# A change to a kernel

A Trainium2 kernel in raw Bass. Each change is traced through the code before it is run; then its result is given, and at the end why.

## The inputs

From the reference program:

~~~python
D_MODEL = 2048
BATCH = 1
SEQ = 256
DEPTH = 1
ML_HEADS = 8
ML_QK_DIM = D_MODEL // 2 // ML_HEADS
ML_V_DIM = D_MODEL // ML_HEADS
ML_QK_WIDTH = ML_HEADS * ML_QK_DIM
ML_WIDTH = ML_HEADS * ML_V_DIM
GATE_SOFTCAP = 15.0
DN_HEADS = 16
DN_HEAD_DIM = D_MODEL // DN_HEADS
DN_WIDTH = DN_HEADS * DN_HEAD_DIM
CONV_WIDTH = 4
CHUNK = 64
NORM_EPS = 1e-6
IN_SIZES = (ML_QK_WIDTH, ML_QK_WIDTH, ML_WIDTH, ML_WIDTH, ML_WIDTH, ML_HEADS, ML_HEADS,
            3 * DN_WIDTH, DN_WIDTH, DN_HEADS, DN_HEADS,
            D_MODEL, D_MODEL)
IN_DIM = sum(IN_SIZES)
OUT_DIM = ML_WIDTH + DN_WIDTH
GRID_W = 64
CTX_LEN = 256
MIX_WIDTH = D_MODEL
DA_HEADS = 8
DA_QK_DIM = 64
DA_V_DIM = 2 * DA_QK_DIM
DA_WIDTH = DA_HEADS * DA_V_DIM
NA_HEADS = 8
NA_HEAD_DIM = 128
NA_WIDTH = NA_HEADS * NA_HEAD_DIM
NA_WIN_ROWS = 8
NA_WIN_COLS = 16
Q_BLOCK = 128
ROPE_BASE = 10000.0
SUBLN_EPS = 1e-5
IN_COLS = 4 * DA_WIDTH + 4 * NA_WIDTH
NA_OFF = 4 * DA_WIDTH
_drawn_inputs = setup_inputs
def setup_inputs(seed=0):
    out = dict(first_inputs(seed))
    for name, value in second_inputs(seed + 1).items():
        if name != "x":
            out[name + "_2"] = value
    return out
def setup_inputs(seed=0):
    import zlib
    import numpy as np
    out = dict(_drawn_inputs(seed))
    spreads = {}
    factors = {'ml_i_bias': 8.0,
     'ml_norm_w': 8.0,
     'dn_norm_w': 4.661,
     'norm_g_2': 8.0,
     'b_mod_2': 4.325,
     'lam_q1_2': 64.0,
     'lam_k1_2': 64.0,
     'lam_q2_2': 6.157,
     'lam_k2_2': 5.509,
     'subln_g_2': 36.472,
     'rpb_2': 8.0,
     'final_g_2': 8.449}
    for name, (base, spread) in spreads.items():
        noise = np.random.default_rng([zlib.crc32(name.encode()), seed]).standard_normal(out[name].shape)
        drawn = base * np.exp(spread * noise) if base else spread * noise
        out[name] = __import__('jax').numpy.asarray(drawn.astype(out[name].dtype))
    for name, factor in factors.items():
        out[name] = (out[name] * factor).astype(out[name].dtype)
    return out
~~~

## The kernel

This version passes the check below. Parts that the changes do not touch are left out, as marked.

~~~python
from collections import namedtuple
from contextlib import ExitStack
import concourse.bass as bass
from concourse import mybir
F32 = mybir.dt.float32
F32R = mybir.dt.float32r
ALU = mybir.AluOpType
ACT = mybir.ActivationFunctionType
AX = mybir.AxisListType.X
T = 256
D = 2048
KT = D // 128
NEG = -1.0e30
KB = 1024
NW, MLW, NG, CV, CC, BM, DNW, SUB, CONV, VCOLS = 0, 16, 32, 48, 64, 80, 128, 129, 130, 322
NR, NH, AHEAD = 5, 5, 3
Unit = namedtuple("Unit", "kind n w row col mode src")
def unit_table():
    t = []
    for n in range(4):
        for kind in range(3):
            t.append(Unit("qkv", 3 * n + kind, "w_in", 0, 8208 + 2048 * kind + 512 * n, "ch", "u"))
# ... lines 23 to 59 left out
def end(kind, n):
    return LAST[NUMBER[kind, n]]
class Steps:
    def __init__(self, sem, steps):
        self.sem, self.place, self.count = sem, {s: i for i, s in enumerate(steps)}, 0
        assert len(self.place) == len(steps)
    def at(self, step, k=0):
        return self.sem, k * len(self.place) + self.place[step] + 1
    def inc(self, step, k=0):
        self.count += 1
        assert self.at(step, k)[1] == self.count, (step, k, self.count)
        return self.sem, 1
def timetable():
    plan = {s: [] for s in range(-1, NS)}
    def steps(stage, first, count, rate=1.0):
        for k in range(count):
            plan[first + int(k / rate)].append(stage)
    steps("u", -1, 3, 100)
    steps("u", 0, 5)
    steps("gates", 5, 13, 1.0)
    steps("cond", 60, 2)
# ... lines 81 to 87 stand in the diff
        for i in range(8):
            steps("mod", 128 + 18 * g + 2 * i, 1)
        steps("mod", 128 + 18 * g + 17, 1)
    for half in range(2):
        steps(("ml", half), end("mlv", 2 * half + 1) + 1, 7)
    steps("ha", end("mlz", 3) + 2, 8, 1.2)
    steps("lam", end("mlz", 3) + 10, 3)
    steps("ctx", end("ga", 3), 1)
    steps("ctx", end("ga", 3) + 6, 3)
    steps("ctx", end("ga", 3) + 9, 9)
    for n in range(4):
        steps(("yae", n), end("ya", n), 5)
    steps("h1", end("ya", 3) + 5, 12)
    steps("hx", end("ya", 3) + 18, 9)
    for k, (kind, m) in enumerate((("kaX", 0), ("kaX", 1), ("qa", 0), ("qa", 1))):
        steps(("rope", k), end(kind, m) + 1, 1)
    steps("atta", end("qa", 1) + 2, 19, 0.5)
    steps("attb", end("qb", 1) + 1, 18, 0.75)
    steps("oa", end("sa", 1) + 2, 4)
    steps("ob", end("sb", 1) + 1, 5)
# ... lines 108 to 114 stand in the diff
            next(stages[name], None)
def hybrid_program(nc, A, out):
    with ExitStack() as ctx:
        def sb(name, shape, dt=F32):
            return ctx.enter_context(nc.sbuf_tensor(name, shape, dt))
        def overlay(nbytes, *alts):
# ... lines 121 to 131 left out
            ctx.enter_context(nc.sbuf_tensor("region_" + alts[0][0][0], [128, nbytes // 4], F32))
# ... lines 133 to 148 left out
        colG = sb("colG", [128, 2, 16])
# ... lines 150 to 160 left out
        rs = sb("rs", [128, 4])
# ... lines 162 to 170 left out
        U = overlay(32 * KB,
                    [("uH", [128, KT, T], F32R), ("uL", [128, KT, T], F32R)],
                    [("kTaX", [128, 8, T], F32), ("vaX", [128, 2, 1024], F32),
                     ("kTbX", [128, 8, T], F32), ("vbX", [128, 2, 1024], F32)],
                    [("oaH", [128, 8, T], F32R), ("oaL", [128, 8, T], F32R),
                     ("obH", [128, 8, T], F32R), ("obL", [128, 8, T], F32R)])
# ... lines 177 to 186 stand in the diff
                    [pad("p9", 31), ("s_junk", [128, D], F32)],
                    [pad("p1", 64), ("xin", [128, 2, D], F32)],
                    [("hH", [128, KT, T], F32R), ("hL", [128, KT, T], F32R), pad("p2", 16),
                     ("thb", [128, 2, 512], F32), ("tmp", [128, 2, 512], F32), pad("p3", 8),
# ... lines 191 to 199 left out
                     ("kTbC", [128, 8, T], F32), ("vbC", [128, 2, 1024], F32)],
                    [pad("p6", 48), ("OB2", [128, 2, 1024], F32), ("SGb", [128, 2, 1024], F32),
                     ("xhat", [128, 2, D], F32)],
# ... lines 203 to 208 stand in the diff
                    [("E1", [128, 512], F32), ("E2", [128, 512], F32), ("att", [128, 2, 512], F32),
                     ("aT", [128, 2, 512], F32), ("bias", [128, 4, 256], F32)],
                    [("fg", [128, D], F32), ("gmat", [128, 2, 128], F32)])
        uH, uL, hH, hL = U["uH"], U["uL"], R["hH"], R["hL"]
# ... lines 213 to 219 stand in the diff
        hres, tha = R["hres"], R["tha"]
        OA, qT2, kTaC, vaC, kTbC, vbC = (R[n] for n in ("OA", "qT2", "kTaC", "vaC", "kTbC", "vbC"))
        OB2, SGb, xhat = R["OB2"], R["SGb"], R["xhat"]
        hfin, res, growb = R["hfin"], R["res"], R["growb"]
# ... lines 224 to 238 stand in the diff
        x_rows = A["x"].rearrange("b (t p) d -> p (b t) d", p=128)
        out_rows = out.rearrange("b (t p) d -> p (b t) d", p=128)
        rpb = A["rpb_by_offset"]
# ... lines 242 to 250 left out
        def sem(name):
            return ctx.enter_context(nc.semaphore(name))
        def steps(name, *names):
            return Steps(sem(name), names)
        x_in = [sem(f"x_in{n}") for n in range(4)]
        ident_in, vcol_in, rb_in, wsm_in = (sem(n + "_in") for n in ("ident", "vcol", "rb", "wsm"))
        mask_in, unit_in, perm_in, cos_in, sin_in, nmask_in, lam_in = (
            sem(n + "_in") for n in ("mask", "unit", "perm", "cos", "sin", "nmask", "lam"))
        raw_in = [sem(f"raw_in{b}") for b in range(NR)]
        wm_in = [sem(f"wm_in{b}") for b in range(2)]
        bias_in = [sem(f"bias_in{b}") for b in range(4)]
        cin_in, x2_in, fw_in, fg_in, h1_in = (sem(n + "_in") for n in ("cin", "x2", "fw", "fg", "h1"))
        spilled = [sem(f"spilled{i}") for i in range(2)]
        stored = [sem(f"stored{n}") for n in range(4)]
# ... lines 265 to 271 left out
        TU, THB, THA, TCTX, THX, TOA, TOB = 0, 8, 16, 24, 32, 40, 44
# ... lines 273 to 322 left out
        IG, FG, EG, BG, AG = slice(0, 8), slice(32, 40), slice(64, 72), slice(64, 80), slice(96, 112)
# ... lines 324 to 327 left out
        g_dve = steps("g_dve", "L0", "L1", "rb", "s", "sa", "ma", "b1", "b2", "be", "mb", "mq", "mc", "ms", "mr", "mp", "mo",
                      "f", "B", "sp", "na", "g", "rowG", "a", "M", "rowM", "x", "colA", "colEn", "colG")
        rows_out = sem("rows_out")
# ... lines 331 to 334 left out
        def gates_pe(e, bank):
# ... lines 336 to 353 left out
            e.wait_ge(*g_act.at("E"))
# ... lines 355 to 360 left out
        def gates_act(e):
            e.wait_ge(wsm_in, 16)
            e.wait_ge(*zero.at("H"))
            for k in range(2):
                e.activation(spread(wsH, k), dense(wsm, k), ACT.Copy).then_inc(*g_act.inc(f"H{k}"))
# ... lines 366 to 370 left out
            e.activation(rw[BG, GB_, :], SB[0][BG, 0:256], ACT.Copy).then_inc(*g_act.inc("gb"))
            e.wait_ge(*g_act.at("t"))
            e.activation(rw[FG, IP, :], rw[IG, TT, :], ACT.Copy, scale=15.0).then_inc(*g_act.inc("ip"))
# ... lines 374 to 391 left out
            e.activation(rw[EG, QQ, :], rw[FG, BB, :], ACT.Exp, scale=-1.0).then_inc(*g_act.inc("E"))
            yield
        def gates_dve(e):
# ... lines 395 to 441 left out
            e.tensor_tensor_scan(out=rw[FG, BB, :], data0=rw[FG, FF, :], data1=rw[FG, FF, :], initial=0.0, op0=add,
                                 op1=ALU.bypass).then_inc(*g_dve.inc("B"))
# ... lines 444 to 468 left out
            e.tensor_copy(colG[:, :, :], s3[:, :, AG]).then_inc(*g_dve.inc("colG"))
            yield
        def gates_pool(e):
            for _ in range(10):
                yield
            e.wait_ge(*g_dve.at("rowM"))
# ... lines 475 to 480 stand in the diff
            e.wait_ge(*says.at("inv"))
            e.tensor_tensor(w, o, o, mul).then_inc(*says.inc("w2"))
# ... lines 483 to 488 left out
        def norm_act(e):
# ... lines 490 to 500 left out
            e.activation(st[:, 4:6], rs[:, 0:2], ACT.Sqrt).then_inc(*nx_act.inc("sqrt"))
            e.wait_ge(*nx_dve.at("rstd"))
            e.activation(xin[:, 1, :], xin[:, 1, :], ACT.Copy, scale=st[:, 5:6]).then_inc(*nx_act.inc("x1"))
        def norm_dve(e):
# ... lines 505 to 507 left out
            e.tensor_scalar(rs[:, 0:2], st[:, 4:6], 1.0 / D, 1e-6, mul, add).then_inc(*nx_dve.inc("var"))
            newton_dve(e, nx_dve, st[:, 4:6], rs[:, 0:2], rs[:, 2:4], nx_act.at("sqrt"))
# ... lines 510 to 523 left out
            e.tensor_tensor(csil[:, :], csil[:, :], vcol[:, CV:CV + 32], mul).then_inc(*cond_dve.inc("s"))
            yield
        cv_act = steps("cv_act", "y", "t")
# ... lines 527 to 538 stand in the diff
        def conv_act(e, r):
            n, kind = divmod(r, 3)
            banks = GB[2 * (r % 2):2 * (r % 2) + 2]
            y, th = yth[:, 0], yth[:, 1]
            e.wait_ge(*slot.at("mm", end("qkv", r)))
# ... lines 544 to 551 left out
            for _ in range(4):
# ... lines 553 to 556 left out
            if kind < 2:
# ... lines 558 to 561 left out
                e.activation(sq[:, :, :], taken(kind, n), ACT.Square).then_inc(*l2_act.inc("sq", m))
# ... lines 563 to 565 left out
                for b in range(2):
                    e.activation(sq[:, 2 * b:2 * b + 2, :], SB[2 + b][:, :], ACT.Ln,
                                 bias=eps[:, 0:1]).then_inc(*l2_act.inc(f"ln{b}", m))
                e.wait_ge(*l2_act.at("ln1", m))
                e.activation(sq[:, :, :], sq[:, :, :], ACT.Exp, scale=-0.5).then_inc(*l2_act.inc("ex", m))
                yield
        def conv_dve(e, r):
# ... lines 573 to 587 left out
            if n and kind < 2:
                e.wait_ge(*qd_dve.at("p3", n - 1))
            elif n:
                e.wait_ge(*qd_pe.at("tv1", n - 1))
# ... lines 592 to 594 left out
        def conv_pe(e, bank, r):
            n, kind = divmod(r, 3)
            if kind < 2:
                m = 2 * n + kind
                for _ in range(7):
                    yield
                e.wait_ge(*l2_act.at("sq", m))
                for b in range(2):
                    claim(e, bank, 2 + b, l2_act.at(f"ln{b}", m))
                    t = e.matmul(SB[2 + b][:, :], ones[:, :], sq[:, 2 * b:2 * b + 2, :], start=True, stop=True,
# ... lines 605 to 607 left out
        def conv_pool(e, r):
            n, kind = divmod(r, 3)
            if kind < 2:
                m = 2 * n + kind
                for _ in range(8):
                    yield
                e.wait_ge(*l2_act.at("ex", m))
                e.tensor_tensor(taken(kind, n), taken(kind, n), sq[:, :, :], mul).then_inc(*l2_pool.inc("n", m))
                yield
# ... lines 617 to 623 stand in the diff
                for h in range(4):
                    m = e.transpose(SB[i][:, 128 * h:128 * h + 128], vv[:, h, 128 * i:128 * i + 128], ident[:, :])
                m.then_inc(*qd_pe.inc(f"tv{i}", n))
            yield
            for h in range(4):
# ... lines 629 to 631 left out
                claim(e, bank, a, qd_dve.at(f"p{h}", n))
                claim(e, bank, a + 1, qd_dve.at(f"p{h}", n), qd_dve.at(f"p{h - 2}", n) if h >= 2 else None)
                e.matmul(SB[a][:, :], qk[:, 4 + h, 0:128], qk[:, h::4, :], start=True, stop=True, skip_group_check=True)
                e.matmul(SB[a + 1][:, 0:256], qk[:, 4 + h, 128:256], qk[:, h::4, 128:256], start=True, stop=True,
                         skip_group_check=True).then_inc(*qd_pe.inc(f"k{h}", n))
                if h % 2:
# ... lines 638 to 649 stand in the diff
            e.wait_ge(*qd_act.at("y5", n))
            e.wait_ge(*qd_dve.at("y5", n))
            claim(e, bank, 2, qd_act.at("x5", n))
            claim(e, bank, 3, qd_dve.at("z5", n))
            for m in range(8):
                c = slice(32 * m, 32 * m + 32)
                for B in range(2):
                    s = slice(64 * B + 32, 64 * B + 64)
                    p = e.matmul(SB[2 + B][64 * B:64 * B + 32, c], Y5[s, m, :], XT[s, m, s], start=True, stop=True,
                                 skip_group_check=True)
                p = e.matmul(SB[2][32:64, c], XT[32:64, m, 32:64], Y5[32:64, m, :], start=True, stop=True,
                             skip_group_check=True)
            p.then_inc(*qd_pe.inc("z5", n))
            yield
# ... lines 664 to 670 stand in the diff
            e.wait_ge(*qd_dve.at("y6", n))
            claim(e, bank, 1, qd_dve.at("z6", n))
            claim(e, bank, 2, qd_act.at("z6", n))
            for m in range(8):
                p = e.matmul(SB[1 + m // 4][0:64, 64 * (m % 4):64 * (m % 4) + 64], Y6[64:128, m, :], XT[64:128, m, 64:128],
                             start=True, stop=True, skip_group_check=True)
            p.then_inc(*qd_pe.inc("z6", n))
            yield
# ... lines 679 to 685 stand in the diff
            e.wait_ge(*qd_act.at("W", n))
            claim(e, bank, 1, qd_dve.at("R", n))
            for h in range(4):
                m = e.matmul(SB[1][:, 128 * h:128 * h + 128], NT[:, h, 128:256], W1[:, h, :], start=True, stop=True,
                             skip_group_check=True)
            m.then_inc(*qd_pe.inc("r", n))
            yield
# ... lines 693 to 699 stand in the diff
            for h in range(4):
                m = e.matmul(SB[3][:, 128 * h:128 * h + 128], PT[:, h, 0:128], U1[:, h, :], start=True, stop=True,
                             skip_group_check=True)
            m.then_inc(*qd_pe.inc("o0", n))
            yield
            e.wait_ge(*qd_dve.at("U2", n))
            claim(e, bank, 0, qd_dve.at("o1", n))
            for h in range(4):
                o = SB[0][:, 128 * h:128 * h + 128]
                e.matmul(o, PT[:, h, 128:256], U1[:, h, :], start=True, stop=False, skip_group_check=True)
                m = e.matmul(o, PT[:, h, 256:384], U2[:, h, :], start=False, stop=True, skip_group_check=True)
# ... lines 711 to 717 stand in the diff
                    e.wait_ge(*qd_dve.at("R", n - 1))
# ... lines 719 to 726 stand in the diff
            e.wait_ge(*qd_pe.at("z5", n))
            e.activation(XT[0:32, :, 32:64], SB[2][0:32, 0:256].rearrange("p (m c) -> p m c", m=8),
                         ACT.Copy).then_inc(*qd_act.inc("t5", n))
            e.activation(X[32:64, :, 0:32], SB[2][32:64, 0:256].rearrange("p (m c) -> p m c", m=8),
                         ACT.Copy).then_inc(*qd_act.inc("x5", n))
            yield
            yield
            e.wait_ge(*qd_pe.at("z6", n))
            e.activation(XT[0:64, 4:8, 64:128], SB[2][0:64, 0:256].rearrange("p (m c) -> p m c", m=4),
                         ACT.Copy).then_inc(*qd_act.inc("z6", n))
            yield
            e.wait_ge(*qd_pe.at("w", n))
            e.activation(W1, four(SB[0]), ACT.Copy).then_inc(*qd_act.inc("W", n))
# ... lines 740 to 743 left out
            e.wait_ge(*qd_pe.at("o1", n))
            for i, b in ((0, 3), (1, 0)):
                for h in range(4):
                    c = 512 * n + 128 * h
                    a = e.activation(OB[:, i, c:c + 128], SB[b][:, 128 * h:128 * h + 128], ACT.Square,
                                     accum_out=r[:, i, h:h + 1])
            a.then_inc(*qd_act.inc("q", n))
            e.wait_ge(*qd_act.at("q", n))
            e.activation(r, r, ACT.Ln, scale=1.0 / 128, bias=eps[:, 0:1]).then_inc(*qd_act.inc("ln", n))
            e.wait_ge(*qd_act.at("ln", n))
# ... lines 754 to 760 stand in the diff
            e.wait_ge(rowG_in, 16 * (n + 1))
            for h in range(4):
                v = e.scalar_tensor_tensor(out=E[:, h, 256:384], in0=E[:, h, 128:256],
                                           scalar=colG[:, 1, 4 * n + h:4 * n + h + 1], in1=mask0[:, 0:128], op0=sub, op1=add)
            v.then_inc(*qd_dve.inc("ea", n))
            e.wait_ge(*qd_dve.at("ea", n))
            for h in range(4):
                v = e.scalar_tensor_tensor(out=E[:, h, 0:256], in0=E[:, h, 0:256],
                                           scalar=colG[:, 0, 4 * n + h:4 * n + h + 1], in1=mask0[:, :], op0=sub, op1=add)
            v.then_inc(*qd_dve.inc("eb", n))
            yield
            sc = 128.0 ** -0.5
            for h in range(4):
                a, b = (SB[0], SB[1]) if h % 2 == 0 else (SB[2], SB[3])
                e.wait_ge(*qd_pe.at(f"k{h}", n))
                if h == 0:
                    e.wait_ge(*qd_act.at("E", n))
                nb = [colNB[:, i, 4 * n + h:4 * n + h + 1] for i in range(2)]
                for o, s, c, f in ((PT[:, h, 0:256], a[:, 0:256], sc, E[:, h, 0:256]),
                                   (PT[:, h, 256:384], b[:, 0:128], sc, E[:, h, 256:384]),
                                   (NT[:, h, 0:256], a[:, 256:512], nb[0], E[:, h, 0:256]),
                                   (NT[:, h, 256:384], b[:, 128:256], nb[1], E[:, h, 256:384])):
                    v = e.scalar_tensor_tensor(out=o, in0=s, scalar=c, in1=f, op0=mul, op1=mul)
# ... lines 784 to 795 stand in the diff
            yield
            e.wait_ge(*qd_pe.at("z5", n))
            e.tensor_copy(XT[64:96, :, 96:128],
                          SB[3][64:96, 0:256].rearrange("p (m c) -> p m c", m=8)).then_inc(*qd_dve.inc("z5", n))
            yield
            e.wait_ge(*qd_pe.at("y6", n))
            e.tensor_copy(Y6[64:128, :, :], SB[0][64:128, :]).then_inc(*qd_dve.inc("y6", n))
            yield
            e.wait_ge(*qd_pe.at("z6", n))
            e.tensor_copy(XT[0:64, 0:4, 64:128],
                          SB[1][0:64, 0:256].rearrange("p (m c) -> p m c", m=4)).then_inc(*qd_dve.inc("z6", n))
            yield
            be = [colBe[:, i, 4 * n:4 * n + 4].unsqueeze(2).to_broadcast([128, 4, 128]) for i in range(2)]
            e.wait_ge(*qd_act.at("W", n))
            e.tensor_tensor(U1, four(SB[0]), be[0], mul).then_inc(*qd_dve.inc("U", n))
            yield
            e.wait_ge(*qd_pe.at("r", n))
            e.tensor_tensor(R2, four(SB[1]), vt[:, 1], add).then_inc(*qd_dve.inc("R", n))
            yield
            e.wait_ge(*qd_pe.at("u", n))
            e.tensor_tensor(U2[:, :, :], four(SB[2]), be[1], mul).then_inc(*qd_dve.inc("U2", n))
            yield
            r = st[:, 8:16].rearrange("p (i h) -> p i h", i=2)
            e.wait_ge(*qd_act.at("rs", n))
            for i, b in ((0, 3), (1, 0)):
# ... lines 821 to 845 stand in the diff
                    e.wait_ge(*qd_pool.at(f"a{k - 1}", n))
                e.tensor_tensor(TB[:, 0:J, 0:r], NB[:, k:k + 1, k + 1:32].to_broadcast([128, J, r]),
                                XB[:, 0:J, k:k + 1].to_broadcast([128, J, r]), mul).then_inc(*qd_pool.inc(f"m{k}", n))
# ... lines 849 to 879 stand in the diff
            if n:
                e.wait_ge(*dz_dve.at("b1", n - 1))
# ... lines 882 to 885 left out
        def dnz_dve(e, n, banks):
            e.wait_ge(*qd_dve.at("o1", n))
# ... lines 888 to 893 left out
            for i in range(2):
                s = OB[:, i, 512 * n:512 * n + 512]
# ... lines 896 to 914 left out
        mq_pe, mq_act, mq_dve = steps("mq_pe", "s"), steps("mq_act", "x"), steps("mq_dve", "ea", "e", "p")
        mv_pe, mv_act, mv_dve = steps("mv_pe", "o"), steps("mv_act", "q0", "q1"), steps("mv_dve", "d0", "d1")
        mn_act, mn_dve = steps("mn_act", "ln", "rs"), steps("mn_dve", "ab", "mx", "inv", "s1", "s2", "x", "h0", "h1")
# ... lines 918 to 921 left out
        def ml_copy_act(e, kind, m, banks):
            e.activation(ml_to(kind, m, 0), banks[0][:, :], ACT.Copy).then_inc(*ml_act.inc("c", ML[kind, m]))
# ... lines 924 to 952 left out
        def mlstm_pool(e, hf):
            for k in range(4):
# ... lines 955 to 959 left out
                e.dma_start(Em[:, h % 2, 0:256], rowMd[h:h + 1, :].partition_broadcast(128)).then_inc(rowM_in[h % 2], 16)
                yield
        def mlstm_act(e, hf):
# ... lines 963 to 976 left out
            e.activation(s, s, ACT.Ln, scale=1.0 / 256, bias=eps[:, 0:1]).then_inc(*mn_act.inc("ln", hf))
            e.wait_ge(*mn_act.at("ln", hf))
            e.activation(s, s, ACT.Exp, scale=-0.5).then_inc(*mn_act.inc("rs", hf))
            yield
        def mlstm_dve(e, hf):
            for k in range(5):
# ... lines 983 to 988 left out
                if k < 4:
# ... lines 990 to 992 left out
                    e.scalar_tensor_tensor(out=m[:, 256:384], in0=m[:, 128:256], scalar=colA[:, 1, h:h + 1],
                                           in1=mask0[:, 0:128], op0=add, op1=add).then_inc(*mq_dve.inc("ea", h))
                    e.wait_ge(*mq_dve.at("ea", h))
# ... lines 996 to 1019 left out
            e.wait_ge(*mn_act.at("rs", hf))
# ... lines 1021 to 1023 left out
            for i in range(2):
                hv = hA[:, i, 1024 * hf:1024 * hf + 1024].rearrange("p (h c) -> p h c", h=4)
                e.tensor_tensor(hv, hv, x[:, i, :].unsqueeze(2).to_broadcast([128, 4, 256]),
# ... lines 1027 to 1029 left out
        mo_dve, mz_dve = steps("mo_dve", "o0", "o1"), steps("mz_dve", "a0", "a1", "b0", "b1")
        MG = [(u.kind, u.n) for u in UNITS if u.kind in ("mlo", "mlz")]
        def ml_gate_act(e, kind, n, banks):
# ... lines 1033 to 1035 left out
            else:
                k, m = MG[q - 1]
                e.wait_ge(*(mo_dve.at("o1", m) if k == "mlo" else mz_dve.at("a1", m)))
# ... lines 1039 to 1061 left out
        lam_dve = steps("lam_dve", "p0", "s0", "p1", "s1", "d", "l", "c")
# ... lines 1063 to 1099 left out
        def modulate_pool(e):
# ... lines 1101 to 1104 left out
                e.dma_start(wmr[n % 2][:, :, :],
                            weights["w_mod"][:, 2 * i:2 * i + 2, 512 * g:512 * g + 512]).then_inc(wm_in[n % 2], 16)
            for g in range(12):
# ... lines 1108 to 1113 stand in the diff
                    yield
                yield
        def modulate_dve(e):
# ... lines 1117 to 1140 left out
        def modulate_pe(e, bank):
            for g in range(12):
                for _ in range(8):
# ... lines 1144 to 1152 left out
        cx_act, cx_dve = steps("cx_act", "q0", "q1", "ln", "rs"), steps("cx_dve", "sc1", "scc", "ss", "x0", "x1")
# ... lines 1154 to 1161 left out
        def context_pool(e):
            e.wait_ge(*mod_dve.at("11.c0"))
            e.dma_start(cin[:, :, :], A["ctx_2"].rearrange("b (t p) d -> p (b t) d", p=128)).then_inc(cin_in, 16)
            for _ in range(12):
                yield
            e.wait_ge(*tr_pe.at("t", TCTX + 7))
            e.dma_start(fw[:, :], A["final_norm_w"].partition_broadcast(128)).then_inc(fw_in, 16)
            yield
        def context_act(e):
# ... lines 1171 to 1180 left out
            e.activation(st[:, 32:34], st[:, 32:34], ACT.Ln, scale=1.0 / D, bias=eps[:, 0:1]).then_inc(*cx_act.inc("ln"))
            e.wait_ge(*cx_act.at("ln"))
            e.activation(st[:, 32:34], st[:, 32:34], ACT.Exp, scale=-0.5).then_inc(*cx_act.inc("rs"))
# ... lines 1184 to 1186 left out
        def context_dve(e):
# ... lines 1188 to 1197 left out
            e.wait_ge(*cx_act.at("rs"))
# ... lines 1199 to 1217 left out
        def out_a_dve(e, n):
            banks = GB[2 * (n % 2):2 * (n % 2) + 2]
            s = slice(512 * n, 512 * n + 512)
            for i in range(2):
                if i == 0:
                    e.wait_ge(*slot.at("mm", end("ya", n)))
# ... lines 1224 to 1247 left out
        def h1_norm_dve(e):
# ... lines 1249 to 1253 left out
            e.wait_ge(*h1_act.at("rs"))
# ... lines 1255 to 1271 left out
        def h1_norm_act(e):
            yield
            e.wait_ge(*h1_dve.at("ss"))
            e.activation(st[:, 48:50], st[:, 48:50], ACT.Ln, scale=1.0 / D, bias=eps[:, 0:1]).then_inc(*h1_act.inc("ln"))
            e.wait_ge(*h1_act.at("ln"))
            e.activation(st[:, 48:50], st[:, 48:50], ACT.Exp, scale=-0.5).then_inc(*h1_act.inc("rs"))
# ... lines 1278 to 1348 left out
        def rope_dve(e, k):
# ... lines 1350 to 1356 left out
            for b in range(2):
                e.wait_ge(*rp_pe.at(f"p{b}", k))
                e.tensor_tensor(att[:, b, :].rearrange("p (h t) -> p h t", h=2),
                                SB[b][:, :].rearrange("p (h t) -> p h t", h=2),
                                sinT[:, :].unsqueeze(1).to_broadcast([128, 2, 256]), mul).then_inc(*rp_dve.inc(f"s{b}", k))
            e.tensor_tensor(d, d, cosT[:, :].unsqueeze(1).to_broadcast([128, 4, 256]), mul).then_inc(*rp_dve.inc("c", k))
# ... lines 1363 to 1404 left out
        def attend_a_act(e):
            for n in range(18):
                if 1 <= n <= 16:
                    e.wait_ge(*aa_pe.at(f"t{n - 1}"))
                    e.activation(aT[:, (n - 1) % 2, :], SB[2][:, :], ACT.Copy).then_inc(*aa_act.inc(f"aT{n - 1}"))
# ... lines 1410 to 1422 left out
            e.activation(ssa[:, :, :], ssa[:, :, :], ACT.Ln, scale=1.0 / 128, bias=eps[:, 1:2]).then_inc(*aa_act.inc("ln"))
            e.wait_ge(*aa_act.at("ln"))
            e.activation(ssa[:, :, :], ssa[:, :, :], ACT.Exp, scale=-0.5).then_inc(*aa_act.inc("rs"))
            yield
        def attend_a_dve(e):
# ... lines 1428 to 1449 left out
            e.wait_ge(*aa_act.at("rs"))
# ... lines 1451 to 1504 left out
        def attend_b_act(e):
            for n in range(18):
                if 1 <= n <= 16:
                    e.wait_ge(*ab_pe.at(f"t{n - 1}"))
                    e.activation(aT[:, (n - 1) % 2, :], SB[2][:, :], ACT.Copy).then_inc(*ab_act.inc(f"aT{n - 1}"))
# ... lines 1510 to 1574 left out
        def silu_b_pool(e):
            e.wait_ge(*slot.at("mm", end("sb", 1)))
# ... lines 1577 to 1597 left out
        def gated_b_pool(e):
            e.wait_ge(*ab_act.at("o15"))
            e.dma_start(fg[:, :], A["final_g_2"].partition_broadcast(128)).then_inc(fg_in, 16)
# ... lines 1601 to 1634 left out
        def out_dve(e, n, banks):
# ... lines 1636 to 1640 left out
            e.wait_ge(*slot.at("mm", end("out", n)))
# ... lines 1642 to 1652 left out
        def last_act(e):
            e.wait_ge(*fin_dve.at("var"))
            e.activation(st[:, 60:62], rs[:, 0:2], ACT.Sqrt).then_inc(*fin_act.inc("sqrt"))
            e.wait_ge(*fin_dve.at("rstd"))
            e.wait_ge(*fm_dve.at("m1", 3))
            for j in range(2):
                r = res[:, 0, 1024 * j:1024 * j + 1024]
                e.activation(r, r, ACT.Copy, scale=st[:, 60:61]).then_inc(*fin_act.inc(f"y{j}"))
                e.wait_ge(*fin_act.at(f"y{j}"))
                e.dma_start(out_rows[:, 0, 1024 * j:1024 * j + 1024], r).then_inc(stored[j], 16)
        def last_dve(e):
# ... lines 1664 to 1667 left out
            e.tensor_scalar(rs[:, 0:2], st[:, 60:62], 1.0 / D, 1e-6, mul, add).then_inc(*fin_dve.inc("var"))
# ... lines 1669 to 1674 left out
        def split_act(e, s):
# ... lines 1676 to 1678 left out
            e.activation(WH[s % NH][:, :, :], raw[s % NR][:, :, :], ACT.Copy).then_inc(*wh.inc("WH", s))
# ... lines 1680 to 1709 left out
        def product_pe(e, s):
# ... lines 1711 to 1716 left out
            if (unit.kind, unit.n) == ("qkv", 0) or (i == 0 and (unit.kind, unit.n) in (
# ... lines 1718 to 1733 left out
        def product_act(e, s):
# ... lines 1735 to 1739 left out
            if k in ("qkv", "yb", "ya", "out"):
# ... lines 1741 to 1758 left out
        def product_dve(e, s):
# ... lines 1760 to 1764 left out
            if k in ("qkv", "gb", "ya", "ga"):
# ... lines 1766 to 1787 left out
        @block.sync
        def _(e):
            for i in range(2):
# ... lines 1791 to 1797 stand in the diff
                if s >= NR:
                    e.wait_ge(*wl.at("WL", s - NR))
# ... lines 1800 to 1807 stand in the diff
                            res[:, 1, 1024 * j:1024 * j + 1024]).then_inc(stored[2 + j], 16)
            for done in stored + spilled:
                e.wait_ge(done, 16)
        @block.scalar
        def _(e):
# ... lines 1813 to 1818 left out
            stages = {"u": turn_act(e, TU, uH, 8, lambda c: col(NW + c), None), "gates": gates_act(e),
# ... lines 1820 to 1825 left out
            stages.update({("cv", r): conv_act(e, r) for r in range(12)})
            stages.update({("quad", n): quad_act(e, n) for n in range(4)})
            stages.update({("ml", hf): mlstm_act(e, hf) for hf in range(2)})
            stages.update({("yae", n): out_a_act(e, n) for n in range(4)})
            take_turns(stages, -1)
            for s in range(NS):
# ... lines 1832 to 1836 left out
                take_turns(stages, s)
            last_act(e)
        @block.vector
        def _(e):
# ... lines 1841 to 1846 left out
            stages = {"u": turn_dve(e, TU, uH, uL, 8, lambda c: col(NW + c), None), "gates": gates_dve(e),
# ... lines 1848 to 1853 left out
            stages.update({("cv", r): conv_dve(e, r) for r in range(12)})
            stages.update({("quad", n): quad_dve(e, n) for n in range(4)})
            stages.update({("ml", hf): mlstm_dve(e, hf) for hf in range(2)})
            stages.update({("yae", n): out_a_dve(e, n) for n in range(4)})
            stages.update({("rope", k): rope_dve(e, k) for k in range(4)})
            take_turns(stages, -1)
            for s in range(NS):
# ... lines 1861 to 1863 left out
                take_turns(stages, s)
            last_dve(e)
        @block.gpsimd
        def _(e):
# ... lines 1868 to 1876 left out
            stages = {"mod": modulate_pool(e), "ctx": context_pool(e), "h1": h1_spill_pool(e), "attb": attend_b_pool(e),
                      "ob": gated_b_pool(e)}
            stages["gates"] = gates_pool(e)
            stages.update({("cv", r): conv_pool(e, r) for r in range(12)})
            stages.update({("ml", hf): mlstm_pool(e, hf) for hf in range(2)})
            stages.update({("quad", n): quad_pool(e, n) for n in range(4)})
            take_turns(stages, -1)
            for s in range(NS):
                if s == end("ga", 0):
                    gate_a_pool(e)
                if s == end("sb", 1):
                    silu_b_pool(e)
                take_turns(stages, s)
        @block.tensor
        def _(e):
            bank = [None] * 4
            e.wait_ge(ident_in, 16)
            stages = {"u": turn_pe(e, bank, TU, xin, 8, nx_dve.at("x0"), nx_act.at("x1")), "gates": gates_pe(e, bank),
                      "hb": turn_pe(e, bank, THB, OB, 8, dz_dve.at("b1", 3)),
# ... lines 1896 to 1901 left out
            stages.update({("cv", r): conv_pe(e, bank, r) for r in range(12)})
            stages.update({("quad", n): quad_pe(e, bank, n) for n in range(4)})
            stages.update({("ml", hf): ml_pe(e, bank, hf) for hf in range(2)})
            stages.update({("rope", k): rope_pe(e, bank, k) for k in range(4)})
            take_turns(stages, -1)
            for s in range(NS):
                product_pe(e, s)
                take_turns(stages, s)
def _constants(np):
    f = np.float32
# ... lines 1912 to 1918 stand in the diff
    perm[c ^ 16, c] = 1.0
    inv = (f(10000.0) ** (-np.arange(16, dtype=f) / f(16))).astype(f)
    tok = np.arange(256)
    pos = np.stack([tok // 64, tok % 64]).astype(f)
    ang = (pos[(c // 32) % 2] * inv[c % 16][:, None]).astype(f)
    sign = np.where((c // 16) % 2 == 0, f(-1), f(1))[:, None]
    cosT, sinT = np.cos(ang).astype(f), (np.sin(ang) * sign).astype(f)
    j = np.arange(128) % 64
    c0 = np.clip(j - 8, 0, 48)[:, None]
    k = np.arange(64)[None, :]
    nmask = np.where((k >= c0) & (k < c0 + 16), f(0), f(NEG)).astype(f)
    return dict(c_ident=ident, c_mask0=mask0, c_unit=unit, c_perm=perm, c_cos=cosT, c_sin=sinT, c_nmask=nmask)
def kernel(**inputs):
    import numpy as np
# ... lines 1933 to 1935 left out
    a = {k: np.ascontiguousarray(v) for k, v in inputs.items()}
# ... lines 1937 to 1939 left out
    arrays["c_vcol"] = np.ascontiguousarray(np.concatenate([
# ... lines 1941 to 1943 left out
    rb = np.zeros((128, 4), np.float32)
# ... lines 1945 to 1949 left out
    arrays["c_lam"] = np.ascontiguousarray(
        np.stack([a[n][0] for n in ("lam_q1_2", "lam_k1_2", "lam_q2_2", "lam_k2_2")])[None])
    off = np.arange(64)[None, :] - np.arange(64)[:, None] + 15
    wide = np.pad(a["rpb_2"][0], ((0, 0), (0, 0), (48, 48)))
    arrays["rpb_by_offset"] = np.ascontiguousarray(wide[:, :, off + 48])
    small = np.concatenate([a["w_in"][0][:, 8192:8208], a["w_in"][0][:, 16400:16432]], axis=1)
    arrays["c_wsm"] = np.ascontiguousarray(small.reshape(16, 128, 48).transpose(1, 0, 2))
    arrays.update(_constants(np))
    nc = _bacc.Bacc("TRN2", target_bir_lowering=False, num_devices=1)
    args = {n: nc.dram_tensor("in_" + n, v.shape, _mybir.dt.from_np(v.dtype), kind="ExternalInput").ap()
            for n, v in arrays.items()}
    out = nc.dram_tensor("out_0", (1, T, D), F32, kind="ExternalOutput").ap()
# ... lines 1962 to 1964 left out
~~~

## The check

Each version is built for the chip and then run in the instruction-level simulator with its race detector on. The run must end, and the outputs must be finite and agree with the reference within bounds. A version can fail by a data race, a semaphore race, a deadlock, NaN or inf, wrong values, a read of memory that it has not written, or a refusal by the build. The simulator fills memory that was never written with NaN and refuses most reads of bytes that still belong to an earlier tile.

## Change 1, to the kernel above

~~~diff
--- before.py
+++ after.py
@@ -81,7 +81,7 @@
     for k in range(12):
         steps(("cv", k), end("qkv", k), 9 if k % 3 < 2 else 6)
     for n in range(4):
-        steps(("quad", n), end("qkv", 3 * n + 2) + 6, 5)
+        steps(("quad", n), end("qkv", 3 * n + 2) + 6, 4)
         steps(("quad", n), end("qkv", 3 * n + 2) + 20, 9)
     steps("hb", end("dnz", 3) + 2, 8, 1.2)
     for g in range(12):
@@ -108,7 +108,6 @@
     steps("row", end("sb", 1) + 6, 4)
     return plan
 PLAN = timetable()
-LEAD = 8
 def take_turns(stages, s):
     for name in PLAN[s]:
         if name in stages:
@@ -177,10 +176,10 @@
         R = overlay(80 * KB,
                     [("qk", [128, 8, T], F32), ("vv", [128, 4, T], F32),
                      ("yth", [128, 2, 4, T], F32),
-                     ("E", [128, 4, 384], F32), ("PT", [128, 4, 384], F32), ("NT", [128, 4, 384], F32),
+                     ("E", [128, 4, 384], F32), ("PT", [128, 4, 384], F32), ("NT", [128, 4, 512], F32),
                      ("NB", [128, 32, 32], F32), ("X", [128, 8, 128], F32), ("XT", [128, 8, 128], F32),
                      ("XB", [128, 8, 32], F32), ("TB", [128, 8, 32], F32), ("Y6", [128, 8, 64], F32),
-                     ("vt", [128, 2, 4, 128], F32), ("U2", [128, 4, 128], F32),
+                     ("vt", [128, 2, 4, 128], F32),
                      ("sq", [128, 4, T], F32), ("OB", [128, 2, D], F32)],
                     [pad("p8", 20), ("wsm", [128, KT, 48], F32), ("wsH", [128, KT, 128], F32R),
                      ("wsL", [128, KT, 128], F32R), ("rw", [128, 12, 256], F32)],
@@ -203,6 +202,8 @@
                     [("hfin", [128, 2, D], F32), ("res", [128, 2, D], F32), pad("p7", 32),
                      ("growb", [128, D], F32)])
         Z = overlay(16 * KB,
+                    [("W1", [128, 4, 128], F32), ("U1", [128, 4, 128], F32), ("R2", [128, 4, 128], F32),
+                     ("U2", [128, 4, 128], F32), ("NTd", [128, 8, 32], F32)],
                     [("wm0", [128, 2, 512], F32), ("wm1", [128, 2, 512], F32), ("macc", [128, 2, 512], F32)],
                     [("cin", [128, 2, D], F32)],
                     [("fw", [128, D], F32)],
@@ -213,7 +214,8 @@
         oaH, oaL, obH, obL = (U[n] for n in ("oaH", "oaL", "obH", "obL"))
         kTaX, vaX, kTbX, vbX = (U[n] for n in ("kTaX", "vaX", "kTbX", "vbX"))
         qk, vv, yth, E, PT, NT, NB = (R[n] for n in ("qk", "vv", "yth", "E", "PT", "NT", "NB"))
-        X, XT, XB, TB, Y6, vt, U2, sq, OB = (R[n] for n in ("X", "XT", "XB", "TB", "Y6", "vt", "U2", "sq", "OB"))
+        X, XT, XB, TB, Y6, vt, sq, OB = (R[n] for n in ("X", "XT", "XB", "TB", "Y6", "vt", "sq", "OB"))
+        W1, U1, R2, U2, NTd = (Z[n][:, :, :] for n in ("W1", "U1", "R2", "U2", "NTd"))
         s_junk, wsm, wsH, wsL, rw, xin = (R[n] for n in ("s_junk", "wsm", "wsH", "wsL", "rw", "xin"))
         thb, yacc = R["thb"], R["yacc"]
         qT, kT, vml, hA, mth, mtmp, Em, PTm = (R[n] for n in ("qT", "kT", "vml", "hA", "mth", "mtmp", "Em", "PTm"))
@@ -224,15 +226,12 @@
         wmr, macc, cin, fw = (Z["wm0"], Z["wm1"]), Z["macc"], Z["cin"], Z["fw"]
         E1, E2, att, aT, bias = (Z[n] for n in ("E1", "E2", "att", "aT", "bias"))
         fg, gmat = Z["fg"], Z["gmat"]
-        W1, U1, R2 = (E[:, :, 128 * i:128 * i + 128] for i in range(3))
         zth = yth[:, 0, :, :].rearrange("p (a b) t -> p a (b t)", a=2)
         ztmp = yth[:, 1, :, :].rearrange("p (a b) t -> p a (b t)", a=2)
         GB = [ctx.enter_context(nc.psum_tensor(f"GB{i}", [128, 512], F32)) for i in range(4)]
         SB = [ctx.enter_context(nc.psum_tensor(f"SB{i}", [128, 512], F32)) for i in range(4)]
         h1d = nc.dram_tensor("h1_spill", [128, 2, D], F32).ap()
         rowGd = nc.dram_tensor("decay_rows", [16, 256], F32).ap()
-        blockd = nc.dram_tensor("diagonal_blocks", [4, 8, 32, 32], F32).ap()
-        inversed = nc.dram_tensor("inverse_columns", [32, 32, 32], F32).ap()
         rowMd = nc.dram_tensor("maximum_rows", [8, 256], F32).ap()
         weights = {n: A[k].rearrange("a (kt p) c -> p (a kt) c", p=128) for n, k in (
             ("w_in", "w_in"), ("w_out", "w_out"), ("w_in2", "w_in_2"), ("w_out2", "w_out_2"), ("w_mod", "w_mod_2"))}
@@ -475,6 +474,11 @@
             e.dma_start(rowGd, rw[AG, QQ, :]).then_inc(rows_out, 16)
             e.dma_start(rowMd, rw[FG, IP, :]).then_inc(rows_out, 16)
             yield
+            yield
+            e.wait_ge(rows_out, 32)
+            e.wait_ge(*g_dve.at("colG"))
+            decays_pool(e, 0)
+            yield
         def newton_dve(e, says, o, v, w, root):
             e.wait_ge(*root)
             e.reciprocal(o, o).then_inc(*says.inc("inv"))
@@ -527,12 +531,9 @@
         cv_dve = steps("cv_dve", *[f"{j}{sh}" for j in range(4) for sh in (1, 2, 3)], "dst")
         l2_pe, l2_act, l2_pool = steps("l2_pe", "s"), steps("l2_act", "sq", "ln0", "ln1", "ex"), steps("l2_pool", "n")
         qd_pe = steps("qd_pe", "tv0", "tv1", "k0", "k1", "k2", "k3", "y5", "z5", "y6", "z6", "w", "r", "u", "o0", "o1")
-        qd_act = steps("qd_act", "vt0", "vt1", "E", "y5", "t5", "x5", "z6", "W", "q", "ln", "rs")
-        qd_dve = steps("qd_dve", "ea", "eb", "p0", "p1", "p2", "p3", "x", "y5", "z5", "y6", "z6", "U", "R", "U2", "o0", "o1")
+        qd_act = steps("qd_act", "vt0", "vt1", "E", "nd", "y5", "t5", "x5", "z6", "W", "q", "ln", "rs")
+        qd_dve = steps("qd_dve", "ea", "eb", "p0", "p1", "p2", "p3", "nb", "x02", "x", "xt13", "xt", "y5", "z5", "y6", "z6", "U", "R", "U2", "o0", "o1")
         qd_pool = steps("qd_pool", "unit", *[f"{x}{k}" for k in range(31) for x in "ma"])
-        zeroX = steps("zeroX", "z")
-        blocks_out, blocks_in, inverses_out, inverses_in = (
-            sem(n) for n in ("blocks_out", "blocks_in", "inverses_out", "inverses_in"))
         rowG_in, rowM_in = sem("rowG_in"), [sem(f"rowM_in{b}") for b in range(2)]
         def taken(kind, n):
             return vv[:, :, :] if kind == 2 else qk[:, 4 * kind:4 * kind + 4, :]
@@ -617,7 +618,6 @@
         def above(B, w, h, c):
             return NT[2 * w * B:2 * w * B + w, h, 256 * c + 2 * w * B + w:256 * c + 2 * w * B + 2 * w]
         def quad_pe(e, bank, n):
-            yield
             e.wait_ge(*cv_dve.at("dst", 3 * n + 2))
             for i in range(2):
                 claim(e, bank, i, qd_act.at(f"vt{i}", n))
@@ -638,12 +638,12 @@
                     yield
             yield
             yield
-            e.wait_ge(*qd_dve.at("x", n))
+            e.wait_ge(*qd_dve.at("x02", n))
             claim(e, bank, 0, qd_act.at("y5", n))
             claim(e, bank, 1, qd_dve.at("y5", n))
             for m in range(8):
                 for B in range(2):
-                    p = e.matmul(SB[B][64 * B + 32:64 * B + 64, 32 * m:32 * m + 32], above(B, 32, m % 4, m // 4),
+                    p = e.matmul(SB[B][64 * B + 32:64 * B + 64, 32 * m:32 * m + 32], above(B, 32, m // 2, m % 2),
                                  X[64 * B:64 * B + 32, m, 64 * B:64 * B + 32], start=True, stop=True, skip_group_check=True)
             p.then_inc(*qd_pe.inc("y5", n))
             yield
@@ -664,7 +664,7 @@
             e.wait_ge(*qd_act.at("x5", n))
             claim(e, bank, 0, qd_dve.at("y6", n))
             for m in range(8):
-                p = e.matmul(SB[0][64:128, 64 * m:64 * m + 64], above(0, 64, m % 4, m // 4), X[0:64, m, 0:64],
+                p = e.matmul(SB[0][64:128, 64 * m:64 * m + 64], above(0, 64, m // 2, m % 2), X[0:64, m, 0:64],
                              start=True, stop=True, skip_group_check=True)
             p.then_inc(*qd_pe.inc("y6", n))
             yield
@@ -679,7 +679,7 @@
             e.wait_ge(*qd_dve.at("z6", n))
             claim(e, bank, 0, qd_dve.at("U", n))
             for h in range(4):
-                m = e.matmul(SB[0][:, 128 * h:128 * h + 128], XT[:, h, :], vt[:, 0, h, :], start=True, stop=True,
+                m = e.matmul(SB[0][:, 128 * h:128 * h + 128], XT[:, 2 * h, :], vt[:, 0, h, :], start=True, stop=True,
                              skip_group_check=True)
             m.then_inc(*qd_pe.inc("w", n))
             yield
@@ -693,7 +693,7 @@
             e.wait_ge(*qd_dve.at("R", n))
             claim(e, bank, 2, qd_dve.at("U2", n))
             for h in range(4):
-                m = e.matmul(SB[2][:, 128 * h:128 * h + 128], XT[:, 4 + h, :], R2[:, h, :], start=True, stop=True,
+                m = e.matmul(SB[2][:, 128 * h:128 * h + 128], XT[:, 2 * h + 1, :], R2[:, h, :], start=True, stop=True,
                              skip_group_check=True)
             m.then_inc(*qd_pe.inc("u", n))
             claim(e, bank, 3, qd_dve.at("o0", n))
@@ -711,7 +711,6 @@
             m.then_inc(*qd_pe.inc("o1", n))
             yield
         def quad_act(e, n):
-            yield
             for i in range(2):
                 e.wait_ge(*qd_pe.at(f"tv{i}", n))
                 if i == 0 and n:
@@ -719,8 +718,19 @@
                 e.activation(vt[:, i], SB[i][:, :], ACT.Copy).then_inc(*qd_act.inc(f"vt{i}", n))
             e.wait_ge(*qd_dve.at("eb", n))
             e.activation(E[:, :, :], E[:, :, :], ACT.Exp).then_inc(*qd_act.inc("E", n))
-            for _ in range(5):
-                yield
+            yield
+            yield
+            yield
+            e.wait_ge(*qd_dve.at("p3", n))
+            if n:
+                e.wait_ge(*qd_dve.at("nb", n - 1))
+            for b in range(4):
+                q = slice(32 * b, 32 * b + 32)
+                a = e.activation(NTd[q, :, :].rearrange("p (h c) r -> p h c r", c=2),
+                                 NT[q, :, :].rearrange("p h (c t) -> p h c t", c=2)[:, :, :, q], ACT.Copy)
+            a.then_inc(*qd_act.inc("nd", n))
+            yield
+            yield
             e.wait_ge(*qd_pe.at("y5", n))
             e.activation(Y5[32:64, :, :], SB[0][32:64, 0:256], ACT.Copy).then_inc(*qd_act.inc("y5", n))
             yield
@@ -754,7 +764,6 @@
             e.activation(r, r, ACT.Exp, scale=-0.5).then_inc(*qd_act.inc("rs", n))
             yield
         def quad_dve(e, n):
-            yield
             if n == 0:
                 e.wait_ge(*g_dve.at("colG"))
                 e.wait_ge(mask_in, 16)
@@ -784,12 +793,27 @@
                 v.then_inc(*qd_dve.inc(f"p{h}", n))
                 if h % 2:
                     yield
-            yield
-            e.wait_ge(inverses_in, 64 * (n + 1))
-            for b in range(3):
+            e.wait_ge(*qd_act.at("nd", n))
+            if n:
+                e.wait_ge(*qd_pool.at("a30", n - 1))
+            e.transpose(NB[:, :, :].rearrange("p k r -> p r k"),
+                        NTd[:, :, :].rearrange("p m r -> p r m").unsqueeze(3).to_broadcast([128, 32, 8, 4]),
+                        ).then_inc(*qd_dve.inc("nb", n))
+            yield
+            e.wait_ge(*qd_pool.at("a30", n))
+            for b in (0, 2, 1, 3):
                 q = slice(32 * b, 32 * b + 32)
-                v = e.transpose(X[q, :, q], XT[q, :, q])
+                v = e.transpose(X[q, :, q].rearrange("p m (j g) -> p j m g", g=4), XB[q, :, :])
+                if b == 2:
+                    v.then_inc(*qd_dve.inc("x02", n))
             v.then_inc(*qd_dve.inc("x", n))
+            e.wait_ge(*qd_dve.at("x", n))
+            for b in (1, 3, 0, 2):
+                q = slice(32 * b, 32 * b + 32)
+                v = e.transpose(XT[q, :, q], X[q, :, q])
+                if b == 3:
+                    v.then_inc(*qd_dve.inc("xt13", n))
+            v.then_inc(*qd_dve.inc("xt", n))
             yield
             e.wait_ge(*qd_pe.at("y5", n))
             e.tensor_copy(Y5[96:128, :, :], SB[1][96:128, 0:256]).then_inc(*qd_dve.inc("y5", n))
@@ -821,25 +845,21 @@
                 e.tensor_tensor(OB[:, i, 512 * n:512 * n + 512].rearrange("p (h c) -> p h c", h=4), four(SB[b]),
                                 r[:, i, :].unsqueeze(2).to_broadcast([128, 4, 128]), mul).then_inc(*qd_dve.inc(f"o{i}", n))
             yield
+        def decays_pool(e, n):
+            e.dma_start(E[:, :, 0:256], rowGd[4 * n:4 * n + 4, :].partition_broadcast(128)).then_inc(rowG_in, 16)
         def quad_pool(e, n):
-            if n == 0:
-                e.wait_ge(rows_out, 32)
-                e.wait_ge(*g_dve.at("colG"))
-            else:
-                e.wait_ge(*qd_dve.at("o1", n - 1))
-            e.dma_start(E[:, :, 0:256], rowGd[4 * n:4 * n + 4, :].partition_broadcast(128)).then_inc(rowG_in, 16)
+            yield
+            yield
             yield
             if n == 0:
                 e.memset(X[:, :, :], 0.0)
-                e.memset(XT[:, :, :], 0.0).then_inc(*zeroX.inc("z"))
+                e.memset(XT[:, :, :], 0.0)
                 e.wait_ge(unit_in, 16)
-            for _ in range(4):
-                yield
-            if n:
-                e.wait_ge(inverses_out, 64 * n)
+            else:
+                e.wait_ge(*qd_dve.at("x", n - 1))
             e.tensor_copy(XB[:, :, :], unit_cols[:, :, :]).then_inc(*qd_pool.inc("unit", n))
             e.wait_ge(*qd_pool.at("unit", n))
-            e.wait_ge(blocks_in, 64 * (n + 1))
+            e.wait_ge(*qd_dve.at("nb", n))
             for k in range(31):
                 J, r = k // 4 + 1, 31 - k
                 if k:
@@ -849,31 +869,9 @@
                 e.wait_ge(*qd_pool.at(f"m{k}", n))
                 e.tensor_tensor(XB[:, 0:J, k + 1:32], XB[:, 0:J, k + 1:32], TB[:, 0:J, 0:r],
                                 add).then_inc(*qd_pool.inc(f"a{k}", n))
-            yield
-        def quad_sp(e, n):
-            for _ in range(4):
-                yield
-            e.wait_ge(*qd_dve.at("p3", n))
-            if n:
-                e.wait_ge(*qd_pool.at("a30", n - 1))
-            for b in range(4):
-                for c in range(2):
-                    e.dma_start(blockd[b, 4 * c:4 * c + 4].rearrange("h k r -> k h r"),
-                                NT[32 * b:32 * b + 32, :, 256 * c + 32 * b:256 * c + 32 * b + 32]).then_inc(blocks_out, 16)
-            e.wait_ge(blocks_out, 128 * (n + 1))
-            for g in range(4):
-                e.dma_start(NB[32 * g:32 * g + 32, :, :], blockd.rearrange("b m k r -> (b m) k r")).then_inc(blocks_in, 16)
-            yield
-            e.wait_ge(*qd_pool.at("a30", n))
-            if n == 0:
-                e.wait_ge(*zeroX.at("z"))
-            for g in range(4):
-                e.dma_start(inversed.rearrange("(j g) p r -> g p j r", g=4)[g],
-                            XB[32 * g:32 * g + 32, :, :]).then_inc(inverses_out, 16)
-            e.wait_ge(inverses_out, 64 * (n + 1))
-            for b in range(4):
-                q = slice(32 * b, 32 * b + 32)
-                e.dma_start(XT[q, :, q], inversed[:, 8 * b:8 * b + 8, :]).then_inc(inverses_in, 16)
+            if n < 3:
+                e.wait_ge(*qd_dve.at("p3", n))
+                decays_pool(e, n + 1)
             yield
         dz_act, dz_dve = steps("dz_act", "t0", "t1"), steps("dz_dve", "a0", "a1", "b0", "b1")
         def dnz_act(e, n, banks):
@@ -1108,6 +1106,7 @@
                 for i in range(8):
                     n = 8 * g + i
                     if n == 0:
+                        e.wait_ge(*qd_pe.at("o1", 3))
                         load(0)
                     if n < 95:
                         load(n + 1)
@@ -1791,7 +1790,6 @@
                 for j in range(2):
                     e.dma_start(xin[:, i, 1024 * j:1024 * j + 1024],
                                 x_rows[:, i, 1024 * j:1024 * j + 1024]).then_inc(x_in[2 * i + j], 16)
-            stages = {("quad", n): quad_sp(e, n) for n in range(4)}
             for s in range(NS):
                 u, i = SLOTS[s]
                 unit = UNITS[u]
@@ -1800,8 +1798,6 @@
                 r = unit.row + 2 * i
                 e.dma_start(raw[s % NR][:, :, :],
                             weights[unit.w][:, r:r + 2, unit.col:unit.col + 512]).then_inc(raw_in[s % NR], 16)
-                if s >= LEAD:
-                    take_turns(stages, s - LEAD)
             for j in range(2):
                 e.wait_ge(*fin_dve.at(f"y{j}"))
                 e.dma_start(out_rows[:, 1, 1024 * j:1024 * j + 1024],
@@ -1912,7 +1908,7 @@
     ident = np.eye(128, dtype=f)
     s, t = np.arange(128)[:, None], np.arange(256)[None, :]
     mask0 = np.where(t < s, f(NEG), f(0)).astype(f)
-    g = np.arange(128)[:, None, None] // 32
+    g = np.arange(128)[:, None, None] % 4
     unit = (np.arange(32)[None, None, :] == 4 * np.arange(8)[None, :, None] + g).astype(f)
     c = np.arange(128)
     perm = np.zeros((128, 128), f)
~~~

### Trace

1. Hunks in order.
- Timetable: the first `quad` run goes from 5 to 4 steps (13 in all); `LEAD` goes.
- R overlay: NT grows to 512 columns and U2 leaves.
- Z overlay: new alternative W1, U1, R2, U2, NTd; the E views and the two DRAM bounce tensors go.
- `gates_pool`: issues `decays_pool(e, 0)`.
- Steps lists: `nd` added to `qd_act`; `nb`, `x02`, `xt13`, `xt` added to `qd_dve`; `zeroX` and the block/inverse semaphores removed.
- `quad_pe`: leading yield gone, waits on `x02`, block order m = 2h+c.
- `quad_act`: gathers NTd. `quad_dve`: three kinds of transpose. `quad_pool`: new waits, next E load at its end. `quad_sp`: removed.
- `modulate_pool`: waits for `o1` of quad 3. `c_unit`: g = p % 4.

2. Space. R in KiB: qk 8, vv 4, yth 8, E 6, PT 6, NT 8, NB 4, X 4, XT 4, XB 1, TB 1, Y6 2, vt 4, sq 4, OB 16. The sum is 80, exactly the region. OB stays at 64..80, over `xin`, as before. In Z: 4 × 2 + 1 = 9 of 16 KiB. It fits.

3. Does the index algebra hold? The vector transpose works on 32×32 blocks, so block b gives out[i, b, j] = in[j, b, i].
- NTd: `"p (h c) r -> p h c r"` takes NT columns 256c + 32b.., so NTd[32b+k, 2h+c, r] is diagonal block b. The top slice is 256+127, so columns 384..511 are never read.
- NB: the input is streamed as r, m, 4 repeats. Block r, position 4m+g, lands on partition 32b+4m+g and is stored through `p k r -> p r k`. Hence NB[32b+4m+g, k, r] = NT_{b,m}[k, r].
- The Pool recurrence is per partition. The unit column is 4j+g with g = p % 4, which matches.
- X: block j of XB[q] has partition 4m+g, column r. It gives out partition r, position 4m+g, stored through `p j m g` at X[r, m, 4j+g]. The old path put XB's r in XT's column and 4j+g in its row, so X is the same transpose. XT then comes from X per m.

4. Is m = 2h+c used everywhere? `above(..., m // 2, m % 2)` appears in y5 and y6; `XT[:, 2 * h, :]` feeds w and `XT[:, 2 * h + 1, :]` feeds u. z5 and z6 work per m. The products are consistent.

5. Are the access patterns legal? Each has at most three free dimensions: X out has steps 4, 128, 1; the NTd input has 1, 32, 0. Partition ranges start at multiples of 32. The operand shapes differ ([32,8,8,4] against [32,8,32]; [128,32,32] against [128,32,8,4]) with equal element counts, 256 and 1024. Whether the builder insists on equal shapes is unseen, and the Trainium skill does not say. This remains a risk, not a finding.

6. Step counts. DVE increments run ea, eb, p0..p3, nb, x02 (after b=2, second in order 0,2,1,3), x, xt13 (after b=3, second in 1,3,0,2), xt, y5. They match the list. ACT runs vt0, vt1, E, nd, y5, which also matches.

7. Turn alignment. DVE call 4 (offset +9) does nb, ACT call 4 does nd, Pool call 4 does the whole recurrence. DVE call 5 (+20) does x and xt. PE call 6 (+21) does y5, as do ACT call 6 and DVE call 6. `p3` is DVE call 3 (+8), so ACT's wait at +9 is behind it. The ring nd → nb → Pool → a30 → x has no back edge. `gates_pool` has 10+1+1+1 = 13 yields for 13 steps, so the decay load is issued at slot 17.

8. Does x02 let PE start too early? y5 reads X rows 0:32 and 64:96, blocks 0 and 2, exactly what x02 covers. z5 reads XT blocks 1 and 3 after DVE's `y5`, a later instruction on a queue that the Trainium skill's PSUM page calls strict FIFO. XT reads X only after `qd_dve.at("x", n)`, so the same-engine read after write is waited for.

9. Removed waits. Pool waited for `o1(n-1)` and `inverses_out`.
- XB reset now waits `x(n-1)`, the last of its four readers.
- TB and NB for trip n follow `nb(n)`, which sits behind all of DVE's trip n-1; nb itself waits `a30(n-1)`.
- NTd is rewritten after `nb(n-1)`.
- The memsets of X and XT precede `unit` on Pool. Each core keeps its own partitions, and DVE waits a30.
- Y5's storage is left out. If it lay in XB there would be an overlap; in TB or NB there is none. No verdict can rest on that.

10. E and its rows. E(n+1) is loaded after `p3(n)`; W1, U1 and R2 no longer live there. `rowG_in` reaches 16(n+1), and each next DMA follows DVE's previous wait, so counts do not mix. For n = 0, `rows_out` 32 and colG come first, so wsH and rw are done. NT reaches 39.5 KiB over rw's start at 39, but DVE has passed `rowG_in`, which follows the row DMAs.

11. Reuse of Z buffers. W(n) comes after ACT waited `R(n-1)`, itself after PE's r. U1 and U2 follow DVE's `o1(n-1)`, which follows ACT's `rs` and so PE's `o1`. These reuses are ordered.

12. Can the new mod wait hang Pool? Mod first turns at slot 128. If the 12 qkv units of 8 slots come first, `end("qkv", 11)` = 95 and quad 3 turns at 101..104 and 115..123, before 128. If dnz units were interleaved, quad 3's Pool work could come later and hang. That unit order is left out; the 128 start, just past 123, fits the first case. The wait orders wm0 after every quad reader of Z.

13. Weighing. No printed line shows a fault. The riskiest new access is PE's early read of X under x02, closed by the transpose order `(0, 2, 1, 3)` with the increment at b == 2. What remains is builder acceptance of unequal transpose shapes, Y5's place and the unit order. The forecast is a pass.

Verdict before the run: it passes the check (chance of passing: 77 in 100).

### Result

The version failed with a data race.

~~~text
RaceCondition: Single-core race (core 0)
READ(XT) without proper synchronization with prior op WRITE(XT) which is Activation instruction #144, but this READ is only synchronized with Activation instructions through #139.
Prior Instruction I-1586 : ACT Activation wait:S[qd_pe]>=10 out=[dt.float32@XT_set+576:[[1024, 64], [128, 4], [1, 64]]] in=[dt.float32@SB2_set:[[512, 64], [1, 256]], 0, 1, 0] func=ActivationFunctionType.Copy  update:S[qd_act]++1
Current Instruction I-10141 :  PE Matmult out=[dt.float32@SB0_set+256:[[512, 128], [1, 128]]] in=[dt.float32@vt_set+256:[[1024, 128], [1, 128]], dt.float32@XT_set+512:[[1024, 128], [1, 128]]] start_tensor_calc=True stop_tensor_calc=True tile_size=(128, 128) tile_position=(0, 0) 
~~~

## Trying a fix

The message's earlier line is `quad_act` writing `XT[0:64, 4:8, 64:128]` after PE's tenth step of trip 0, `z6`; +576 is m = 4, column 64. Its current line is the `w` product with h = 2: `vt_set+256` is head 2 and `XT_set+512` is again m = 4. PE is synchronized with Activation only through #139, while the write is #144. `quad_pe` waits there for DVE's `z6`, which covers m = 0..3. The old `XT[:, h, :]` stayed in those four; the change's `XT[:, 2 * h, :]` reads m = 0, 2, 4, 6, so ACT's half is needed too. Step 4 checked indices, not this order. PE must wait for `qd_act` `z6` before `w`. The `u` product reads m = 5 and 7 as well, but follows on the same queue and already waits through ACT's `W`.

~~~diff
--- before.py
+++ after.py
@@ -678,4 +678,5 @@
             yield
             e.wait_ge(*qd_dve.at("z6", n))
+            e.wait_ge(*qd_act.at("z6", n))
             claim(e, bank, 0, qd_dve.at("U", n))
             for h in range(4):
~~~

The new wait puts both halves of the `z6` copies before the first `w` product, so every even m is ordered. No step or byte is added, and ACT's `z6` needs only PE's earlier `z6`, so no cycle arises. The `y5`, `z5`, `y6` and `z6` products read blocks whose waits cover all eight m. The run had reached trip 0's `w`; a fault in later trips or at the Z handover could still have been hidden, though none shows in the printed lines. Chance of passing: 88 in 100.

The patched version passed the check.

The pass confirms that the missing order was ACT's `z6` before the `w` product, and that no second fault showed behind it; the patched version was not run on a chip. The patch cures the fault. It orders slightly more than it must: heads 0 and 1 read m = 0 and 2, which ACT's copy does not touch, so the same wait could stand inside the `w` loop just before h = 2.

## Why change 1 failed

The rule that engines meet only through semaphores is stated by the Trainium skill ("Trainium Architecture — The Big Picture"). In the old kernel `w` stayed in DVE's half, and `u` read `XT[:, 4 + h, :]` behind `e.wait_ge(*qd_act.at("W", n))`. On a chip the two copies run independently (not run): a late ACT copy leaves zeros, or the previous group's corner, in heads 2 and 3.

The trace in hindsight. Step 4 checked the new order m = 2h+c for index agreement only and concluded "The products are consistent". No step asked who writes each corner of XT, or whether the waits around `w` still covered the blocks now read.

Step 8 traced the early reads under x02 and the route to z5, but stopped before y6, z6 and w. Step 9 listed removed waits, yet this fault removes none: a kept wait stopped being sufficient. Step 13's "No printed line shows a fault" is therefore false, and its riskiest access, the x02 read, was in fact closed.

The 80 KiB of step 2, the step counts of step 6 and the turn alignment of step 7 hold. The pass of the patched version settles the three open risks of step 13 for this check: the build took the unequal transpose shapes, and neither Y5's place nor the unit order made it fail.

To carry over. When a change renumbers the blocks of a buffer whose halves are written by two engines, list for every reader the new indices beside each writer's range, and check that each writer's write to those blocks is ordered before that read, by a direct wait or through a chain of waits, even where no wait was edited.
